# A change to a kernel

A Trainium2 kernel in Tile. Each change is traced through the code before it is run; then its result is given, and at the end why.

## The inputs

From the reference program:

~~~python
D_MODEL = 2048
BATCH = 1
SEQ = 256
DEPTH = 1
CHUNK = 64
GDN_HEAD_DIM = 128
GDN_WIDTH = D_MODEL // 2
GDN_HEADS = GDN_WIDTH // GDN_HEAD_DIM
SC_WIDTH = D_MODEL - GDN_WIDTH
GDN_CONV = 4
SC_CONV = 3
FFN_CONV = 3
N_MEM = 256
XATTN_HEADS = 4
XATTN_HEAD_DIM = D_MODEL // XATTN_HEADS
D_FF = ((8 * D_MODEL // 3 + 255) // 256) * 256
N_MIX_IN = 4 * GDN_WIDTH + 2 * GDN_HEADS + 3 * SC_WIDTH
EPS = 1e-6
Q_BLOCK = 128
HEAD_WIDTH = 128
MLA_HEADS = (D_MODEL // 2) // HEAD_WIDTH
MLA_NOPE_DIM = 128
MLA_ROPE_DIM = 64
MLA_V_DIM = 128
MLA_QK_DIM = MLA_NOPE_DIM + MLA_ROPE_DIM
MLA_Q_RANK = 768
MLA_KV_RANK = 512
MLA_WIDTH = MLA_HEADS * MLA_V_DIM
FOX_HEADS = (D_MODEL // 2) // HEAD_WIDTH
FOX_HEAD_DIM = HEAD_WIDTH
FOX_WIDTH = FOX_HEADS * FOX_HEAD_DIM
D_MIX = MLA_WIDTH + FOX_WIDTH
ROPE_THETA = 10000.0
NORM_EPS = 1e-6
IN_SPLITS = (MLA_Q_RANK, MLA_KV_RANK, MLA_ROPE_DIM, MLA_WIDTH,
             FOX_WIDTH, FOX_WIDTH, FOX_WIDTH, FOX_HEADS, FOX_WIDTH)
def setup_inputs(seed=0):
    out = dict(first_inputs(seed))
    for name, value in second_inputs(seed + 1).items():
        if name != "x":
            out[name + "_2"] = value
    return out
def setup_inputs(seed=0):
    import zlib
    import numpy as np
    out = dict(_drawn_inputs(seed))
    spreads = {}
    factors = {'gdn_out_norm': 7.736,
     'xattn_norm': 8.0,
     'mem_norm': 8.0,
     'ffn_norm': 4.529,
     'g_q_latent_2': 8.0,
     'g_kv_latent_2': 6.037,
     'g_post_2': 30.931,
     'b_forget_2': 64.0}
    for name, (base, spread) in spreads.items():
        noise = np.random.default_rng([zlib.crc32(name.encode()), seed]).standard_normal(out[name].shape)
        drawn = base * np.exp(spread * noise) if base else spread * noise
        out[name] = __import__('jax').numpy.asarray(drawn.astype(out[name].dtype))
    for name, factor in factors.items():
        out[name] = (out[name] * factor).astype(out[name].dtype)
    return out
~~~

## The kernel

This version passes the check below. Parts that the changes do not touch are left out, as marked.

~~~python
import math
from contextlib import ExitStack
import numpy as np
import concourse.bass as bass
import concourse.tile as tile
from concourse import mybir
F32 = mybir.dt.float32
F32R = mybir.dt.float32r
I32 = mybir.dt.int32
AF = mybir.ActivationFunctionType
ALU = mybir.AluOpType
AX = mybir.AxisListType
PSUM = bass.MemoryType.PSUM
MUL, ADD, SUB, MAXI, MINI = ALU.mult, ALU.add, ALU.subtract, ALU.max, ALU.min
P = 128
TOK = 256
D = 2048
KD = D // P
EPS = 1e-6
DFF = 5632
NFF = DFF // P
BIG = 1.0e30
_C = {}
_n = 0
for _name, _w in (
    ("mix", 16), ("xat", 16), ("memn", 16), ("ffn", 16), ("fin", 16), ("pre", 16),
    ("gconv", 96), ("sconv", 24), ("fconv", 264), ("gout", 1), ("gq", 6), ("gkv", 4),
    ("alog", 8), ("dtb", 8), ("bf", 8), ("invf", 1), ("sign", 1), ("hpi", 1),
):
    _C[_name] = (_n, _w)
    _n += _w
NCOL = _n
LEVELS = (16, 32, 64)
NMAT = 4 + len(LEVELS) + 2
MEM_AT = 100
WARM = 6
SECTIONS = ((0, 16), (16, 32), (32, 44))
class Ev:
    def __init__(self):
        self.ok = False
class XT(Ev):
    def __init__(self, b=None):
        super().__init__()
        if b is not None:
            self.make(b)
    def make(self, b):
        self.t = b.S("x", dt=F32R)
        self.hi = self.t[:, 0:TOK]
        self.lo = self.t[:, TOK : 2 * TOK]
class Meter:
    COST = {"scalar_tensor_tensor": 0.5, "tensor_tensor": 0.45, "tensor_reduce": 0.4, "activation": 0.45, "copy": 0.45}
    def __init__(self, eng):
        self.eng, self.spent = eng, 0.0
    def __getattr__(self, name):
        self.spent += self.COST.get(name, 0.2)
        return getattr(self.eng, name)
class Job(list):
    def __init__(self):
        super().__init__()
        self.st = {"joined": False}
    def join(self):
        self.st["joined"] = len(self) == 2
        return self
class Half:
    def __init__(self, b, n):
        self.b, self.sl, self.ok = b, {}, [False] * n
    def __getitem__(self, i):
        if i // 2 not in self.sl:
            self.sl[i // 2] = self.b.S("hf")
        return self.sl[i // 2][:, (i % 2) * TOK : (i % 2 + 1) * TOK]
    def slab(self, j):
        self[2 * j]
        return self.sl[j]
def fl(ap):
    return ap.bitcast(F32)
def r3(ap, n):
    return ap.rearrange("p (a b) -> p a b", a=n)
def bc(col, n):
    return col.unsqueeze(2).to_broadcast([P, col.shape[1], n])
def bcm(mat, n):
    return mat.unsqueeze(1).to_broadcast([P, n, mat.shape[1]])
def block_rows(d):
    return bass.AP(tensor=d.tensor, offset=0, ap=[[P, P], [P * P + P, 4], [1, P]])
def block_diag(d):
    return bass.AP(tensor=d.tensor, offset=0, ap=[[16 * P + 16, 32], [P, 16], [1, 16]])
class Builder:
    SPARE = (1.55, 1.7)
    LOOK_HI = 3
    LOOK_LO = 2
    NRAW = 8
    def __init__(self, ctx, tc, A):
        self.tc, self.nc, self.A = tc, tc.nc, A
        nc = self.nc
        self.V, self.AC, self.G, self.T = Meter(nc.vector), Meter(nc.scalar), nc.gpsimd, nc.tensor
        self.cp = ctx.enter_context(tc.tile_pool(name="cp", bufs=1))
        self.wp = ctx.enter_context(tc.tile_pool(name="wp", bufs=1))
        self.sp = ctx.enter_context(tc.tile_pool(name="sp", bufs=1))
        self.mp = ctx.enter_context(tc.tile_pool(name="mp", bufs=4, space=PSUM))
        self.dp = ctx.enter_context(tc.tile_pool(name="dp", bufs=1, space=bass.MemoryType.DRAM))
        self.qp = ctx.enter_context(tc.tile_pool(name="qp", bufs=4, space=PSUM))
        self.n = 0
        self.gens, self.fresh, self.posts = [], [], []
        self.left = [0.0, 0.0]
        self.psfree, self.mmlive = 4, 0
    def _t(self, pool, w, tag, bufs, nm, dt):
        self.n += 1
        return pool.tile([P, w], dt, tag=tag, bufs=bufs, name=f"{nm}{self.n}")
    def S(self, nm, dt=F32):
        return self._t(self.sp, 512, "s", 55, nm, dt)
    def H(self, nm):
        return self._t(self.sp, TOK, "h", 18, nm, F32)
    def Cc(self, nm):
        return self._t(self.sp, 16, "c", 40, nm, F32)
    def ps(self):
        assert self.psfree > 0
        self.psfree -= 1
        return self._t(self.qp, 512, "q", 4, "ps", F32)
    def psdone(self, n=1):
        self.psfree += n
    def pre(self):
        while not self.pres:
            yield
        return self.pres.pop(0)
    def col(self, name, i=0, n=1):
        o = _C[name][0] + i
        return self.cst[:, o : o + n]
    def add(self, gen):
        self.fresh.append(gen)
    def step(self):
        m = (self.V, self.AC)
        for i in range(2):
            self.left[i] = min(self.left[i] + self.SPARE[i], self.SPARE[i])
        self.gens += self.fresh
        self.fresh = []
        for g in list(self.gens):
            for i in range(2):
                self.left[i] -= m[i].spent
                m[i].spent = 0.0
            if min(self.left) <= 0:
                return
            try:
                next(g)
            except StopIteration:
                self.gens.remove(g)
    def need(self, ev):
        n = 0
        while not ev.ok:
            self.run_posts()
            self.step()
            n += 1
            assert n < 300, "work that never gets ready"
    def run_posts(self):
        while self.posts and all(e.ok for e in self.posts[0][0]):
            _, g = self.posts.pop(0)
            try:
                next(g)
                self.fresh.append(g)
            except StopIteration:
                pass
    def unit(self, src, F, mm, post=None):
        return (src, F, mm, post)
    def mmbank(self):
        n = 0
        while self.mmlive >= 4:
            self.run_posts()
            if self.mmlive >= 4:
                self.step()
            n += 1
            assert n < 300, "no bank gets free"
        self.mmlive += 1
        return self._t(self.mp, 512, "m", 4, "mm", F32)
    def rel(self):
        self.mmlive -= 1
    def highs(self, ps, hi, j0, xs, k0, n, first):
        for j in range(n):
            x = xs[k0 + j]
            self.need(x)
            self.T.matmul(ps, hi[:, (j0 + j) * P : (j0 + j + 1) * P], x.t, start=first and j == 0, stop=False)
    def lows(self, ps, lo, j0, xs, k0, n):
        for j in range(n):
            self.T.matmul(ps[:, 0:TOK], lo[:, (j0 + j) * P : (j0 + j + 1) * P], xs[k0 + j].hi,
                          start=False, stop=False)
    def blocks(self, ps, hi, lo, j0, xs, k0, n, first, last, held=()):
        m = n - 1 if last else n
        self.highs(ps, hi, j0, xs, k0, m, first)
        if last:
            self.need(xs[k0 + m])
        for h in held:
            self.lows(ps, *h)
        self.lows(ps, lo, j0, xs, k0, n)
        if last:
            self.T.matmul(ps, hi[:, (j0 + m) * P : (j0 + m + 1) * P], xs[k0 + m].t, start=first and m == 0, stop=True)
    def merge(self, ps, out):
        t = self.H("mg")
        self.AC.copy(t, ps[:, TOK:])
        yield
        self.V.tensor_tensor(out, ps[:, 0:TOK], t, ADD)
        self.rel()
    def times(self, ps, out, R):
        t = self.H("ms")
        yield from self.merge(ps, t)
        while not R.ok:
            yield
        dst = out
        if not isinstance(out, bass.AP):
            dst = yield from out
        self.V.tensor_tensor(dst, t, R.b, MUL)
        return dst
    def scaled_pre(self, ps, R):
        pre = []
        def get():
            pre.append((yield from self.pre()))
            return pre[0][:, 4:]
        yield from self.times(ps, get(), R)
        return pre[0]
    def jobB(self, w, ui, parts, xs, post, srcs=None):
        units, k0 = Job(), 0
        st = units.st
        K = sum(parts)
        for i, nk in enumerate(parts):
            def mm(hi, lo, k0=k0, nk=nk):
                if k0 == 0:
                    st["ps"] = self.mmbank()
                    if st["joined"]:
                        self.highs(st["ps"], hi, 0, xs, 0, nk, True)
                        st["held"] = [(lo, 0, xs, 0, nk)]
                        return
                self.blocks(st["ps"], hi, lo, 0, xs, k0, nk, k0 == 0, k0 + nk == K, st.pop("held", ()))
            last = i == len(parts) - 1
            pf = (lambda: [((), post(st["ps"]))]) if last else None
            src = self.A[w][ui + i] if srcs is None else srcs[i]
            units.append(self.unit(src, nk * P, mm, pf))
            k0 += nk
        return units
    def jobB_pair(self, w, ui, nk, xs, posts):
        st = {}
        def mm(hi, lo):
            for n in range(2):
                st[n] = self.mmbank()
                self.blocks(st[n], hi, lo, n * nk, xs, 0, nk, True, True)
        pf = lambda: [((), posts[n](st[n])) for n in range(2)]
        return [self.unit(self.A[w][ui], 2 * nk * P, mm, pf)]
    def jobA(self, w, ui, K, xs, post, ready=(), early=None):
        st, units, held = {}, [], []
        n = K // 2
        def half(hi, lo, i, t):
            for j in range(2):
                k = 2 * i + j
                x = xs[k]
                self.need(x)
                c, s, ps = slice(j * 512, (j + 1) * 512), slice(t * P, (t + 1) * P), st["ps"][t]
                self.T.matmul(ps, x.hi[:, s], hi[:, c], start=k == 0, stop=False)
                self.T.matmul(ps, x.hi[:, s], lo[:, c], start=False, stop=False)
                self.T.matmul(ps, x.lo[:, s], hi[:, c], start=False, stop=k == K - 1)
        for i in range(n):
            def mm(hi, lo, i=i):
                if i == 0:
                    st["ps"] = [self.mmbank(), self.mmbank()]
                half(hi, lo, i, 0)
                held.append((hi, lo, i))
                if early and n - 1 > i >= n - self.LOOK_LO - 2:
                    return
                if early and i == n - 1:
                    for _ in early(st["ps"][0]):
                        pass
                while held:
                    half(*held.pop(0), 1)
            last = i == n - 1
            pf = (lambda: [(ready, post(st["ps"]))]) if last else None
            units.append(self.unit(self.A[w][ui + i], 1024, mm, pf))
        return units
    @staticmethod
    def skew(jobs, m):
        out = []
        for i in range(max(len(j) for j in jobs[:m])):
            for j in jobs[:m]:
                if i < len(j):
                    out.append(j[i])
        for j in jobs[m:]:
            out += j.join()
        return out
    def load(self, i):
        if i < len(self.units):
            src, F = self.units[i][:2]
            r = self._t(self.wp, 1024, "raw", self.NRAW, "raw", F32)
            self.nc.sync.dma_start(r[:, 0:F], src[:, 0:F])
            self.raw[i] = r
    def split_hi(self, i):
        if i < len(self.units):
            F = self.units[i][1]
            hi = self._t(self.wp, 1024, "whi", self.LOOK_HI + 1, "whi", F32R)
            self.nc.scalar.copy(hi[:, 0:F], self.raw[i][:, 0:F])
            self.whi[i] = hi
    def split_lo(self, i, parts=1):
        if i < len(self.units):
            F = self.units[i][1]
            cuts = [(j * F // parts, (j + 1) * F // parts) for j in range(parts)]
            lo = self._t(self.wp, 1024, "wlo", self.LOOK_LO + 2, "wlo", F32R)
            r, h = self.raw.pop(i), fl(self.whi[i])
            for c in cuts:
                self.nc.vector.tensor_tensor(lo[:, c[0] : c[1]], r[:, c[0] : c[1]], h[:, c[0] : c[1]], SUB)
            self.wlo[i] = lo
            self.load(i + self.NRAW)
    def stream(self, units, hooks):
        for i in range(len(self.whi), self.LOOK_HI):
            self.split_hi(i)
        for i in range(len(self.wlo), self.LOOK_LO):
            self.split_lo(i)
        for i, u in enumerate(units):
            self.split_hi(i + self.LOOK_HI)
            self.split_lo(i + self.LOOK_LO)
            for h in hooks.get(id(u), ()):
                h()
            u[2](self.whi.pop(i), self.wlo.pop(i))
            if u[3] is not None:
                self.posts += u[3]()
            self.run_posts()
            self.step()
        while self.posts or self.gens or self.fresh:
            self.run_posts()
            self.step()
    def split(self, src, x, s=slice(0, TOK)):
        self.AC.copy(x.hi[:, s], src)
        self.V.tensor_tensor(x.lo[:, s], src, fl(x.hi[:, s]), SUB)
    def rsq(self, v, w):
        y, q = self.Cc("ry")[:, 0:w], self.Cc("rq")[:, 0:w]
        self.AC.activation(y, v, AF.Sqrt)
        yield
        self.V.reciprocal(y, y)
        self.V.tensor_tensor(q, y, y, MUL)
        self.V.scalar_tensor_tensor(q, q, -0.5, v, MUL, MUL)
        self.V.scalar_tensor_tensor(y, q, 1.5, y, ADD, MUL)
        return y
    def split_tile(self, src):
        hi, lo = self.S("th", dt=F32R), self.S("tl", dt=F32R)
        self.AC.copy(hi, src)
        self.V.tensor_tensor(lo, src, fl(hi), SUB)
        return hi, lo
    def mm3(self, ps, a, b, first, last):
        self.T.matmul(ps, a[0], b[0], start=first, stop=False)
        self.T.matmul(ps, a[0], b[1], start=False, stop=False)
        self.T.matmul(ps, a[1], b[0], start=False, stop=last)
    def sums(self, accs):
        yield
        while self.psfree < 1:
            yield
        ps = self.ps()
        for i, a in enumerate(accs):
            a = a if isinstance(a, list) else [a]
            for t in range(2):
                for j, b in enumerate(a):
                    self.T.matmul(ps[:, 2 * i + t : 2 * i + t + 1], b[:, t * P : (t + 1) * P],
                                  self.ones[:, 0:1], start=j == 0, stop=j == len(a) - 1)
        return ps
    def spread(self, cols, n):
        w = self.S("dg")
        for i in range(n):
            self.V.tensor_scalar(w[:, i * P : (i + 1) * P], self.ones, cols[:, i : i + 1], None, MUL)
        yield
        yield
        while self.psfree < 1:
            yield
        ps = self.ps()
        for i in range(n):
            self.T.transpose(ps[:, i * P : (i + 1) * P], w[:, i * P : (i + 1) * P], self.ident)
        return ps
    def g_rms(self, R, acc, width):
        ps = yield from self.sums([acc])
# ... lines 369 to 373 left out
        ps = yield from self.spread(R.c, 2)
# ... lines 375 to 379 left out
    def prep(self, src, gain, x, acc, first):
        self.AC.activation(x.hi, src, AF.Identity, scale=gain)
        if first:
            self.AC.activation(acc, src, AF.Square)
        else:
            sq = self.H("sq")
            self.AC.activation(sq, src, AF.Square)
            self.G.tensor_tensor(acc, acc, sq, ADD)
        yield
        self.V.scalar_tensor_tensor(x.lo, src, gain, fl(x.hi), MUL, SUB)
        x.ok = True
    def conv(self, pre, taps, K):
        t = self.H("cv")
        o = 4 - (K - 1)
        yield
        self.AC.activation(t, pre[:, o : o + TOK], AF.Identity, scale=taps[:, 0:1])
        yield
        for j in range(1, K):
            self.V.scalar_tensor_tensor(t, pre[:, o + j : o + j + TOK], taps[:, j : j + 1], t, MUL, ADD)
        self.pres.append(pre)
        return t
    def constants(self):
        nc, A = self.nc, self.A
        self.cst = self.cp.tile([P, NCOL], F32, name="cst")
        self.mats = self.cp.tile([P, NMAT * P], F32, name="mats")
        self.neg = self.cp.tile([P, 3 * P], F32, name="neg")
        self.mixg = self.cp.tile([P, KD], F32, name="mixg")
# ... lines 407 to 411 left out
        self.pres = [self.cp.tile([P, 4 + TOK], F32, name=f"pre{i}") for i in range(4)]
        for p in self.pres:
            self.G.memset(p[:, 0:4], 0.0)
    def late_constants(self):
        self.nc.sync.dma_start(self.mats, self.A["mats"])
        self.nc.sync.dma_start(self.cst, self.A["cst"])
    def bias(self):
        for i in (0, 2):
            self.G.tensor_copy(self.neg[:, i * P : (i + 1) * P], self.causal)
        self.G.memset(self.neg[:, P : 2 * P], 0.0)
# ... lines 422 to 425 left out
        def get(j, q):
            q.dma_start(raws[j], self.A["xT"][:, j * 512 : (j + 1) * 512])
# ... lines 428 to 436 left out
        ps = self.ps()
# ... lines 438 to 486 left out
    def softplus(self, z, w):
        m, n, y, e = (self.Cc("sp")[:, 0:w] for _ in range(4))
        V = self.V
# ... lines 490 to 501 left out
    def p_ba(self, ps):
        V, AC = self.V, self.AC
# ... lines 504 to 525 left out
        sp = yield from self.softplus(z, 16)
# ... lines 527 to 540 left out
        G = self.gG
# ... lines 542 to 562 left out
    def p_qkv(self, j, h, dst):
        def post(ps):
            pre = yield from self.scaled_pre(ps, self.r_mix)
            t = yield from self.conv(pre, self.col("gconv", j * 4, 4), 4)
            yield
            self.AC.activation(dst[h], t, AF.Silu)
            dst.ok[h] = True
        return post
    def p_z(self, dst, h):
        def post(ps):
            t = self.H("z")
            yield from self.times(ps, t, self.r_mix)
            yield
            self.AC.activation(dst[h], t, AF.Silu)
            dst.ok[h] = True
        return post
    def g_gdn(self, g, t, done, base):
        V, AC, G, T = self.V, self.AC, self.G, self.T
# ... lines 581 to 587 left out
        def get(n=1):
            while self.psfree < n:
                yield
            return [self.ps() for _ in range(n)]
        while not (self.gates.ok and all(kT.ok) and all(qT.ok)):
            yield
        E = self.dec[g, t]
# ... lines 595 to 626 left out
        rk = yield from self.rsq(kss, 4)
        while not all(vT.ok):
            yield
        (pv,) = yield from get(1)
        for h in h4:
            T.transpose(pv[:, c(h)], vT[h][:, hs], self.ident)
        c1, c2 = self.Cc("c1")[:, 0:4], self.Cc("c2")[:, 0:4]
        V.tensor_tensor(c1, self.gb[:, gs], rk2, MUL)
        V.tensor_tensor(c2, self.gb[:, gs], rk, MUL)
        V.tensor_tensor(r3(A, 4), r3(A, 4), bc(c1, P), MUL)
        yield
        vb = self.S("vb")
        V.tensor_tensor(r3(vb, 4), r3(pv, 4), bc(c2, P), MUL)
        self.psdone()
        dma(block_rows(self.dA[t]), r3(A, 4))
        kd = self.S("kd")
        if t == 0:
            G.tensor_tensor(r3(kd, 4), r3(ktm, 4), bc(self.gD[:, gs], P), MUL)
        else:
            V.tensor_tensor(c1, c1, self.gE[:, gs], MUL)
            G.tensor_tensor(r3(kd, 4), r3(ktm, 4), bc(c1, P), MUL)
        yield
        yield
        dma(r3(base.z[t * 32 : t * 32 + 32], 16), block_diag(self.dA[t]))
        base.n += 1
        L = self.S("L")
        G.tensor_tensor(r3(L, 4), r3(A, 4), bcm(self.lev[0], 4), MUL)
        while not base.ok:
            yield
        yield
        dma(block_diag(self.dX[t]), r3(base.w[t * 32 : t * 32 + 32], 16))
        yield
        yield
        X = self.S("X")
        dma(r3(X, 4), block_rows(self.dX[t]))
        yield
        yield
        yield
        for s in range(len(LEVELS)):
            last = s == len(LEVELS) - 1
            (pt,) = yield from get(1)
            for h in h4:
                T.transpose(pt[:, c(h)], X[:, c(h)], self.ident)
            yield
            Y = self.S("Y")
            AC.copy(Y, pt)
            self.psdone()
            yield
            (p1,) = yield from get(1)
            for h in h4:
                if last:
                    T.matmul(p1[0:64, hi(h)], A[64:P, lo(h)], Y[64:P, hi(h)], start=True, stop=True)
                else:
                    T.matmul(p1[:, c(h)], L[:, c(h)], Y[:, c(h)], start=True, stop=True)
            if s + 2 < len(LEVELS):
                L = self.S("L")
                G.tensor_tensor(r3(L, 4), r3(A, 4), bcm(self.lev[s + 1], 4), MUL)
            yield
            ms = self.S("ms")
            if last:
                AC.copy(r3(ms, 4)[0:64, :, 64:P], r3(p1, 4)[0:64, :, 64:P])
            else:
                AC.copy(ms, p1)
            self.psdone()
            yield
            (py,) = yield from get(1)
            for h in h4:
                if last:
                    T.matmul(py[0:64, hi(h)], X[0:64, lo(h)], ms[0:64, hi(h)], start=True, stop=True)
                else:
                    T.matmul(py[:, c(h)], ms[:, c(h)], X[:, c(h)], start=True, stop=True)
            yield
            if last:
                y3 = r3(Y, 4)[0:64, :, 64:P]
                V.tensor_tensor(y3, y3, r3(py, 4)[0:64, :, 64:P], SUB)
            else:
                V.tensor_tensor(X, X, py, SUB)
            self.psdone()
            yield
        if t == 0:
            (pu,) = yield from get(1)
            for h in h4:
                T.matmul(pu[:, c(h)], Y[:, c(h)], vb[:, c(h)], start=True, stop=True)
            yield
            u = self.S("u")
            AC.copy(u, pu)
            self.psdone()
            yield
            ps_, po = yield from get(2)
            for h in h4:
                T.matmul(ps_[:, c(h)], kd[:, c(h)], u[:, c(h)], start=True, stop=True)
            for h in h4:
                T.matmul(po[:, c(h)], kq[:, c(h)], u[:, c(h)], start=True, stop=True)
            yield
            st = self.S("st")
            AC.copy(st, ps_)
            self.psdone()
            self.state[g] = st
            o = self.S("o")
            V.tensor_copy(o, po)
            self.psdone()
        else:
            (pw,) = yield from get(1)
            for h in h4:
                T.matmul(pw[:, c(h)], kd[:, c(h)], Y[:, c(h)], start=True, stop=True)
            yield
            wT = self.S("wT")
            AC.activation(wT, pw, AF.Identity, scale=-1.0)
            self.psdone()
            while g not in self.state:
                yield
            st = self.state[g]
            yield
            pu, pq = yield from get(2)
            for h in h4:
                T.matmul(pu[:, c(h)], Y[:, c(h)], vb[:, c(h)], start=True, stop=False)
                T.matmul(pu[:, c(h)], wT[:, c(h)], st[:, c(h)], start=False, stop=True)
            for h in h4:
                T.matmul(pq[:, c(h)], qT[h][:, hs], st[:, c(h)], start=True, stop=True)
            yield
            u, o = self.S("u"), self.S("o")
            AC.copy(u, pu)
            V.tensor_tensor(r3(o, 4), r3(pq, 4), bc(self.gE[:, gs], P), MUL)
            self.psdone(2)
            yield
            (po,) = yield from get(1)
            for h in h4:
                T.matmul(po[:, c(h)], kq[:, c(h)], u[:, c(h)], start=True, stop=True)
            yield
            V.tensor_tensor(o, o, po, ADD)
            self.psdone()
        osq = self.S("osq")
        AC.activation(osq, o, AF.Square)
        yield
        v = self.Cc("ov")[:, 0:4]
        V.tensor_reduce(v, r3(osq, 4), AX.X, ADD)
        V.scalar_tensor_tensor(v, v, 1.0 / P, qss, MUL, ADD)
        f = yield from self.rsq(v, 4)
        V.tensor_tensor(r3(o, 4), r3(o, 4), bc(f, P), MUL)
        yield
        yield
        while not all(zT.ok):
            yield
        (po,) = yield from get(1)
        for h in h4:
            T.transpose(po[:, c(h)], o[:, c(h)], self.ident)
        yield
        y = self.S("y")
        for j in range(2):
            V.scalar_tensor_tensor(
                r3(y, 4)[:, 2 * j : 2 * j + 2], r3(po, 4)[:, 2 * j : 2 * j + 2], self.col("gout"),
                r3(zT.slab(j), 2)[:, :, hs], MUL, MUL)
        self.psdone()
        for h in h4:
            AC.copy(self.y[g * 4 + h].hi[:, hs], y[:, c(h)])
        yield
        for h in h4:
            x = self.y[g * 4 + h]
            V.tensor_tensor(x.lo[:, hs], y[:, c(h)], fl(x.hi[:, hs]), SUB)
        done.append(t)
        if len(done) == 2:
            for h in h4:
                self.y[g * 4 + h].ok = True
    def g_base(self, base):
        V = self.V
        while base.n < 2:
            yield
        z, w = r3(base.z[0:64], 16), r3(base.w[0:64], 16)
        V.tensor_copy(base.w[0:64], self.eye16[0:64])
        yield
        yield
        spent = 0
        for i in range(1, 16):
            p = base.tmp[0:64, 0 : i * i].rearrange("p (c j) -> p c j", c=i)
            V.tensor_tensor(p, z[:, i, 0:i].unsqueeze(1).to_broadcast([64, i, i]),
                            w[:, 0:i, 0:i].rearrange("p j c -> p c j"), MUL)
            V.tensor_reduce(w[:, i, 0:i], p, AX.X, ADD, negate=True)
            spent += 2 * i * i + 240
            if spent > 1300:
                spent = 0
                yield
        base.ok = True
    def g_groups(self):
        zero = self.zero
        self.dA = [self.dp.tile([4 * P + 4, P], F32, name=f"dA{t}") for t in range(2)]
        self.dX = [self.dp.tile([4 * P + 4, P], F32, name=f"dX{t}") for t in range(2)]
        yield
        for t in range(2):
            self.nc.sync.dma_start(block_rows(self.dX[t]), r3(zero, 4))
        zero = self.zero = None
        for g in range(2):
            done, base = [], Ev()
            base.n, base.z, base.w, base.tmp = 0, self.H("bz"), self.H("bw"), self.H("bt")
            for h in range(4):
                self.y[g * 4 + h] = XT(self)
            live = [self.g_gdn(g, 0, done, base), self.g_gdn(g, 1, done, base), self.g_base(base)]
            while live:
                for x in list(live):
                    try:
                        next(x)
                    except StopIteration:
                        live.remove(x)
                yield
    def p_sc(self, kind, f):
        def post_c(ps):
            self.scc[f] = self.H("scc")
            yield from self.merge(ps, self.scc[f])
        def post_h(ps):
            t = self.H("sch")
            yield from self.merge(ps, t)
            pre = yield from self.pre()
            self.V.tensor_tensor(t, t, self.scc[f], MUL)
            yield
            self.G.tensor_tensor(pre[:, 4:], t, self.r2_mix, MUL)
            yield
            t = yield from self.conv(pre, self.col("sconv", f * 3, 3), 3)
            self.scv[f] = t
        def post_b(ps):
            b = self.H("scb")
            yield from self.times(ps, b, self.r_mix)
            while f not in self.scv:
                yield
            self.V.tensor_tensor(b, b, self.scv[f], MUL)
            x = self.y[8 + f] = XT(self)
            self.AC.copy(x.hi, b)
            yield
            self.V.tensor_tensor(x.lo, b, fl(x.hi), SUB)
            x.ok = True
        return {"c": post_c, "h": post_h, "b": post_b}[kind]
    def g_mem(self):
        acc = self.H("macc")
        rs = {}
        def load(j):
            rs[j] = self.S("mr")
            self.nc.sync.dma_start(rs[j], self.A["memT"][:, j * 512 : (j + 1) * 512])
        load(0)
        yield
        load(1)
        yield
        for j in range(8):
            r = rs.pop(j)
            two = []
            for i in range(2):
                k = 2 * j + i
                self.xm[k] = XT(self)
                s = r[:, i * TOK : (i + 1) * TOK]
                two.append(self.prep(s, self.col("memn", k), self.xm[k], acc, k == 0))
                next(two[i])
            if j + 2 < 8:
                load(j + 2)
            yield
            for g in two:
                yield from g
            yield
        yield from self.g_rms(self.r_mem, acc, D)
    def p_scaled(self, dst, n, R):
        def post(ps):
            def get():
                return dst[n]
                yield
            yield from self.times(ps, get(), R)
            dst.ok[n] = True
            return
            yield
        return post
    def p_query(self, x):
        def post(ps):
            t = self.H("xq")
            yield from self.merge(ps, t)
            x.make(self)
            self.AC.copy(x.hi, t)
            yield
            self.V.tensor_tensor(x.lo, t, fl(x.hi), SUB)
            x.ok = True
        return post
    def p_plain(self, dst, n):
        def post(ps):
            yield from self.merge(ps, dst[n])
            dst.ok[n] = True
        return post
    def p_values(self, dst, n, R):
        def post(ps):
            for t in range(2):
                v = dst[t, n] = self.S("val")
                self.AC.activation(v, ps[t], AF.Identity, scale=R.c[:, t : t + 1])
                self.rel()
            return
            yield
        return post
    def p_resid(self, n, xs, gain, acc, after=None):
        def post(ps):
            r = self.res[n]
            self.V.tensor_tensor(r, ps[:, TOK:], r, ADD)
            self.V.tensor_tensor(r, ps[:, 0:TOK], r, ADD)
            self.rel()
            xs[n] = XT(self)
            yield from self.prep(r, self.col(gain, n), xs[n], acc, n == 0)
            if n == KD - 1:
                yield
                yield from after()
        return post
    def g_xhead(self, h):
        V, AC, T = self.V, self.AC, self.T
        Q = self.xq[h]
        part = lambda p, a, n: [x[:, a : a + n] for x in p]
        kk = []
        for j in range(2):
            kk.append(self.split_tile(self.xk.sl.pop(2 * h + j)))
            yield
        while not (all(x.ok for x in Q) and self.r_x.ok and self.psfree):
            yield
        ps = self.ps()
        for t in range(2):
            for i in range(4):
                q = [y[:, t * P : (t + 1) * P] for y in (Q[i].hi, Q[i].lo)]
                self.mm3(ps[:, t * TOK : (t + 1) * TOK], q, part(kk[i // 2], (i % 2) * TOK, TOK), i == 0, i == 3)
            if t == 0 and h < 3:
                yield
        yield
        mx, nm, sm = (self.Cc("sm")[:, 0:2] for _ in range(3))
        V.tensor_reduce(mx, r3(ps, 2), AX.X, MAXI)
        V.scalar_tensor_tensor(nm, mx, -1.0, self.rs_x, MUL, MUL)
        pr = self.S("pr")
        for t in range(2):
            AC.activation(pr[:, t * TOK : (t + 1) * TOK], ps[:, t * TOK : (t + 1) * TOK], AF.Exp,
                          bias=nm[:, t : t + 1], scale=self.rs_x[:, t : t + 1], accum_out=sm[:, t : t + 1])
        self.psdone()
        yield
        V.reciprocal(sm, sm)
        for t in range(2):
            s = pr[:, t * TOK : (t + 1) * TOK]
            V.tensor_scalar(s, s, sm[:, t : t + 1], None, MUL)
        vv = [self.split_tile(self.xv.pop((m, h))) for m in range(2)]
        yield
        while self.psfree < 1:
            yield
        ps = self.ps()
        for m in range(2):
            for t in range(2):
                T.transpose(ps[:, m * TOK + t * P : m * TOK + (t + 1) * P],
                            pr[:, t * TOK + m * P : t * TOK + (m + 1) * P], self.ident)
        yield
        pT, pL = self.S("pT", dt=F32R), self.S("pT", dt=F32R)
        AC.copy(pT, ps)
        V.tensor_tensor(pL, ps, fl(pT), SUB)
        self.psdone()
        yield
        for j in range(2):
            while self.psfree < 1:
                yield
            po = self.ps()
            for i in range(2):
                dv = 2 * j + i
                for m in range(2):
                    self.mm3(po[:, i * TOK : (i + 1) * TOK], part(vv[m], dv * P, P),
                             part((pT, pL), m * TOK, TOK), m == 0, m == 1)
            yield
            new = [XT(self) for _ in range(2)]
            for i in range(2):
                AC.copy(new[i].hi, po[:, i * TOK : (i + 1) * TOK])
            for i in range(2):
                V.tensor_tensor(new[i].lo, po[:, i * TOK : (i + 1) * TOK], fl(new[i].hi), SUB)
                new[i].ok = True
                self.xo[h * 4 + 2 * j + i] = new[i]
            self.psdone()
    def p_gate(self, i):
        def post(ps):
            pre = yield from self.scaled_pre(ps, self.r_f)
            t = yield from self.conv(pre, self.col("fconv", i * 3, 3), 3)
            yield
            self.AC.activation(t, t, AF.Silu)
            self.fg[i] = t
        return post
    def p_up(self, i):
        def post(ps):
            pre = yield from self.scaled_pre(ps, self.r_f)
            t = yield from self.conv(pre, self.col("fconv", (NFF + i) * 3, 3), 3)
            while i not in self.fg:
                yield
            self.V.tensor_tensor(t, t, self.fg[i], MUL)
            x = self.u[i]
            self.AC.copy(x.hi, t)
            yield
            self.V.tensor_tensor(x.lo, t, fl(x.hi), SUB)
            x.ok = True
        return post
    def p_down(self, n, last):
        def post(ps):
            r = self.res[n]
            self.V.tensor_tensor(r, ps[:, TOK:], r, ADD)
            self.V.tensor_tensor(r, ps[:, 0:TOK], r, ADD)
            self.rel()
            if not last:
                return
            x = self.x2[n] = XT(self)
            gf, g12 = self.col("fin", n), self.g12[:, n : n + 1]
            self.AC.activation(x.hi, r, AF.Identity, scale=g12)
            first = n == 0
            s1, s2 = (self.acc1, self.acc2) if first else (self.H("s1"), self.H("s2"))
            self.AC.activation(s1, r, AF.Square)
            self.AC.activation(s2, r, AF.Square, scale=gf)
            yield
            self.V.scalar_tensor_tensor(x.lo, r, g12, fl(x.hi), MUL, SUB)
            x.ok = True
            if not first:
                self.G.tensor_tensor(self.acc1, self.acc1, s1, ADD)
                self.G.tensor_tensor(self.acc2, self.acc2, s2, ADD)
            self.G.tensor_scalar(r, r, gf, None, MUL)
            if n == KD - 1:
                yield
                yield from self.g_two_norms()
        return post
    def g_two_norms(self):
        V = self.V
        ps = yield from self.sums([self.acc1, self.acc2])
# ... lines 1042 to 1050 left out
        ps = yield from self.spread(y, 4)
# ... lines 1052 to 1062 left out
    def g_turn(self):
        dma = self.nc.sync.dma_start
        d = self.dp.tile([D, TOK], F32, name="turn")
# ... lines 1066 to 1087 left out
    def p_lat(self, n, count, xs, gain, acc, R, width):
        def post(ps):
            z = self.H("lat")
            yield from self.merge(ps, z)
            x = xs[n] = XT(self)
            g = self.col(gain, n)
# ... lines 1094 to 1101 left out
            if n == count - 1:
                while not self.rr.ok:
                    yield
                q = yield from self.sums([acc])
# ... lines 1106 to 1117 left out
    def g_rope_tables(self):
        V, AC = self.V, self.AC
# ... lines 1120 to 1156 left out
    def p_rf(self, ps):
        V = self.V
# ... lines 1159 to 1174 left out
        sp = yield from self.softplus(z, 16)
# ... lines 1176 to 1188 left out
    def p_qrope(self, j):
        def post(ps):
            r, q, z = self.H("qr"), self.H("qq"), [self.qr[2 * j + i] for i in range(2)]
            for i in range(2):
                self.G.memset(z[i][64 - 64 * i : 128 - 64 * i], 0.0)
            yield from self.merge(ps, r)
            yield
            yield from self.rope(r, q, [z[i][64 * i : 64 * i + 64] for i in range(2)])
            for i in range(2):
                self.qr.ok[2 * j + i] = True
        return post
    def g_head(self, score, vals, hcol, out, i, mla):
        V, AC, T = self.V, self.AC, self.T
        spans = ((0, 0, P), (1, P, 3 * P))
        bias = None
        if not mla:
            while not (self.cum_ev.ok and self.rr.ok):
                yield
            cols = self.Cc("ck")[:, 0:2]
# ... lines 1208 to 1214 left out
        bias = self.neg if bias is None else bias
        while not score.ready():
            yield
        while self.psfree < 1:
            yield
        ps = self.ps()
# ... lines 1221 to 1239 left out
        ps = self.ps()
# ... lines 1241 to 1246 left out
        yield
        while not (all(k in vals for k in ((0, i // 4), (1, i // 4))) and self.psfree):
            yield
        ps = self.ps()
# ... lines 1251 to 1257 left out
        out.ok[hcol] = True
    def g_chain(self, gens):
        for g in gens:
            yield from g
    def mla_score(self, h):
        def score(ps):
            kn, qn, kr, qr = self.kn[h], self.qn[h], self.kr, self.qr[h]
            for t, a, w in ((0, 0, P), (1, P, TOK)):
                s = slice(t * P, (t + 1) * P)
                self.T.matmul(ps[:, a : a + w], qn[:, s], kn[:, 0:w], start=True, stop=False)
                self.T.matmul(ps[:, a : a + w], qr[:, s], kr[:, 0:w], start=False, stop=True)
        score.ready = lambda: (self.kn.ok[h] and self.qn.ok[h] and self.qr.ok[h] and self.kr_ev.ok
                               and self.F_q.ok and self.rsq_ok())
        return score
    def rsq_ok(self):
        if not self.scaled:
            self.V.tensor_scalar(self.keep[:, 6:8], self.F_q.c, 192.0 ** -0.5, None, MUL)
            self.scaled = True
        return True
    def fox_score(self, h):
        def score(ps):
            k, q = self.fk[h], self.fq[h]
            for t, a, w in ((0, 0, P), (1, P, TOK)):
                s = slice(t * P, (t + 1) * P)
                self.T.matmul(ps[:, a : a + w], q[:, s], k[:, 0:w], start=True, stop=True)
        score.ready = lambda: self.fk.ok[h] and self.fq.ok[h]
        return score
    def p_outgate(self, i):
        def post(ps):
# ... lines 1287 to 1289 left out
            self.AC.activation(g, g, AF.Silu)
            while not self.oat.ok[i]:
                yield
            self.V.tensor_tensor(g, g, self.oat[i], MUL)
# ... lines 1294 to 1299 left out
    def p_last(self, n):
        def post(ps):
            if n == 0:
                self.ss = self.Cc("ss")
            for t in range(2):
                self.last_part(ps[t], t, n)
            if n == 2:
                warm = self.Cc("warm")
                self.AC.activation(warm[:, 0:1], self.ones[:, 0:1], AF.Sqrt)
            return
            yield
        return post
    def last_part(self, ps, t, n):
        o = self.og[t, n] = self.S("o")
        sq = self.S("sq")
        self.AC.activation(sq, ps, AF.Square, accum_out=self.ss[:, 4 * t + n : 4 * t + n + 1])
        self.V.tensor_tensor(o, ps, self.gpost[n], MUL)
        self.rel()
    def g_out(self, ps, t):
        V, AC, G = self.V, self.AC, self.G
        self.last_part(ps, t, 3)
        v = self.Cc("v")[:, 0:1]
        V.tensor_reduce(v, self.ss[:, 4 * t : 4 * t + 4], AX.X, ADD)
        V.tensor_scalar(v, v, 1.0 / D, EPS, MUL, ADD)
        r = yield from self.rsq(v, 1)
        for m in range(4):
            o, x = self.og[t, m], self.xt[t, m]
            V.scalar_tensor_tensor(o, o, r, x, MUL, ADD)
            q = self.nc.scalar if m % 2 and t else self.nc.sync
            q.dma_start(self.A["out"][t * P : (t + 1) * P, m * 512 : (m + 1) * 512], o)
    @staticmethod
    def order(gd, zz, sc):
        return gd[0:12] + zz[0:4] + sc[0:6] + gd[12:24] + zz[4:8] + sc[6:]
    def build(self):
        A = self.A
        self.constants()
        keep = self.cp.tile([P, 96], F32, name="keep")
# ... lines 1337 to 1342 left out
        self.xt = {}
        self.state, self.scc, self.scv, self.fg = {}, {}, {}, {}
        self.qT, self.kT, self.vT, self.zT = ([Half(self, 4) for _ in range(2)] for _ in range(4))
        units, hooks = [], {}
        def at(u, f):
            hooks.setdefault(id(u), []).append(f)
        class Lazy(dict):
            def __init__(s, b):
                super().__init__()
                s.b = b
            def __missing__(s, k):
                n = 0
                while k not in s:
                    s.b.run_posts()
                    s.b.step()
                    n += 1
                    assert n < 400, "an operand that is never made"
                return s[k]
        self.y, self.xm = Lazy(self), Lazy(self)
        self.raw = {}
        h8 = (8, 8)
        W = "w_mix_in"
# ... lines 1365 to 1390 left out
        def load_res():
            for j in range(8):
                self.nc.sync.dma_start(self.res.slab(j), A["xT"][:, j * 512 : (j + 1) * 512])
        def after_x():
            yield from self.g_rms(self.r_x, self.acc_x, D)
            self.rs_x = self.keep[:, 8:10]
            self.V.tensor_scalar(self.rs_x, self.r_x.c, 512.0 ** -0.5, None, MUL)
        def after_f():
            yield from self.g_rms(self.r_f, self.acc_f, D)
        def resid(n, xs, gain, accname, after):
            def post(ps):
                if n == 0:
                    setattr(self, accname, self.H(accname))
                yield from self.p_resid(n, xs, gain, getattr(self, accname), after)(ps)
            return post
# ... lines 1406 to 1428 left out
                def mk(i=i):
                    self.u[i] = XT(self)
# ... lines 1431 to 1437 left out
                def __init__(s, a):
                    s.a = a
                def __getitem__(s, k):
                    return self.u[s.a + k]
# ... lines 1442 to 1451 left out
        W = "w_in_2"
        rr = (self.rr,)
        kvl, ql = Lazy(self), Lazy(self)
        def lat(n, count, xs, gain, name, R, width):
            def post(ps):
                if n == 0:
                    setattr(self, name, self.H(name))
                yield from self.p_lat(n, count, xs, gain, getattr(self, name), R, width)(ps)
            return post
# ... lines 1461 to 1467 left out
        def mk_kr():
            self.kr = self.H("kr")
# ... lines 1470 to 1484 left out
        def mla():
            hs = [self.g_head(self.mla_score(h), self.mv, h, self.oat, h, True) for h in range(8)]
            self.add(self.g_chain(hs[0::2]))
            self.add(self.g_chain(hs[1::2]))
# ... lines 1489 to 1494 left out
        def mk_y(i):
            def f():
                self.y2[i] = XT(self)
            return f
        gates = [pj(11 + n if n < 8 else 27 + n, self.p_outgate(n)) for n in range(16)]
        def fox():
            hs = [self.g_head(self.fox_score(h), self.fvv, 8 + h, self.oat, h, False) for h in range(8)]
            self.add(self.g_chain(hs[0::2]))
            self.add(self.g_chain(hs[1::2]))
# ... lines 1504 to 1508 left out
        def load_gpost():
            for n in range(4):
                g = self.S("gp")
                self.nc.sync.dma_start(g, A["gpost"][:, n * 512 : (n + 1) * 512])
                self.gpost.append(g)
# ... lines 1514 to 1523 left out
        self.g12 = self.cp.tile([P, 16], F32, name="g12")
        self.stream(units, hooks)
    def p_down_(self, n, last):
        def post(ps):
            if last and n == 0:
                self.acc1, self.acc2 = self.H("a1"), self.H("a2")
            yield from self.p_down(n, last)(ps)
        return post
def emit(tc, A):
    with ExitStack() as ctx:
        b = Builder(ctx, tc, A)
        with tc.manual_schedule():
            b.build()
def _colmajor(v, n):
    return np.ascontiguousarray(np.asarray(v, np.float32).reshape(n, P).T)
def _b(w):
    w = np.asarray(w)
    K, N = w.shape
    kt = K // P
    t = w.reshape(kt, P, N // P, P).transpose(2, 1, 0, 3)
    n = t.shape[0]
    return np.ascontiguousarray(t.reshape(n, P, kt // 8, 8 * P).transpose(0, 2, 1, 3)).reshape(-1, P, 8 * P)
def _a(w):
    w = np.asarray(w)
    K, N = w.shape
    t = w.reshape(K // P // 2, 2, P, N // 512, 512).transpose(3, 0, 2, 1, 4)
    return np.ascontiguousarray(t).reshape(-1, P, 1024)
# ... lines 1551 to 1556 left out
    def put(name, a):
        s, w = _C[name]
        c[:, s : s + w] = a
# ... lines 1560 to 1621 left out
def kernel(**inputs):
    import concourse.bacc as bacc
    from concourse.bass_utils import run_bass_kernel_spmd
    arrays = pack(inputs)
    nc = bacc.Bacc("TRN2", target_bir_lowering=False, num_devices=1)
    A = {k: nc.dram_tensor(k, v.shape, mybir.dt.from_np(v.dtype), kind="ExternalInput").ap()
         for k, v in arrays.items()}
    A["out"] = nc.dram_tensor("out", (TOK, D), F32, kind="ExternalOutput").ap()
    with tile.TileContext(nc) as tc:
        emit(tc, A)
    r = run_bass_kernel_spmd(nc, [arrays], core_ids=[0])
    return r.results[0]["out"].reshape(1, TOK, D)
~~~

## The check

Each version is built for the chip and then run in the instruction-level simulator with its race detector on. The run must end, and the outputs must be finite and agree with the reference within bounds. A version can fail by a data race, a semaphore race, a deadlock, NaN or inf, wrong values, a read of memory that it has not written, or a refusal by the build. The simulator fills memory that was never written with NaN and refuses most reads of bytes that still belong to an earlier tile. Tile gives a tile its slot at its first write; tiles of one tag take their slots in the order in which the code first writes them, while other ready work may be reordered; a deadlock over slots is found when the kernel is built.

## Change 1, to the kernel above

~~~diff
--- before.py
+++ after.py
@@ -130,9 +130,9 @@
         m = (self.V, self.AC)
         for i in range(2):
             self.left[i] = min(self.left[i] + self.SPARE[i], self.SPARE[i])
-        self.gens += self.fresh
-        self.fresh = []
-        for g in list(self.gens):
+        now, new, self.fresh = self.fresh + self.gens, self.fresh, []
+        self.gens += new
+        for g in now:
             for i in range(2):
                 self.left[i] -= m[i].spent
                 m[i].spent = 0.0
@@ -829,11 +829,14 @@
                 yield
     def p_sc(self, kind, f):
         def post_c(ps):
-            self.scc[f] = self.H("scc")
-            yield from self.merge(ps, self.scc[f])
+            c = self.H("scc")
+            yield from self.merge(ps, c)
+            self.scc[f] = c
         def post_h(ps):
             t = self.H("sch")
             yield from self.merge(ps, t)
+            while f not in self.scc:
+                yield
             pre = yield from self.pre()
             self.V.tensor_tensor(t, t, self.scc[f], MUL)
             yield
~~~

### Trace

1. The diff, hunk by hunk.
   - Hunk 1, `step`: the visiting order of generators. `now` is `self.fresh + self.gens`, `self.gens` still receives the new ones at its end, and `self.fresh` becomes an empty list. It names no tile. Through emission order it reaches tags "h" (18), "s" (55), "c" (40), "m" (4) and "q" (4), and the four `pres`.
   - Hunk 2, `post_c`: `self.scc[f]` is assigned after the merge, not before. It is one "h" tile of 256 columns.
   - Hunk 2, `post_h`: a Python wait `while f not in self.scc` before `self.pre()`.
   - No instruction, shape, bank, pool or semaphore is added.

2. List bookkeeping in `step`. The tuple's right side is evaluated first, so with gens = [a, b] and fresh = [c], `now` = [c, a, b], `new` = [c] and fresh = []. After `self.gens += new`, gens = [a, b, c]. A finished c is removed by `self.gens.remove(g)`, and c is present there. `now` is a separate list, so removal does not disturb the loop. A generator that calls `self.add` inside the loop appends to the new empty list. If `min(self.left) <= 0` returns before c is visited, c is already in gens and is kept. Nothing is lost or visited twice.

3. How far the order can move. A generator is in front only in the `step` that takes it from `fresh`; afterwards it stands in arrival order. So a newcomer gains at most one segment over an elder, namely when the elder was cut off by the budget or is due later in the same step. Correctness now turns on pairs of posts whose second segments depend on arrival order.

4. The short-convolution pair. In `post_c`, the first `next` in `run_posts` emits `AC.copy(t, ps[:, TOK:])` and yields; the next segment emits `V.tensor_tensor(out, ...)`, the first write of scc. In a starved step c stays at the end, then h arrives fresh and goes ahead. Would h read scc unwritten? The key `f` appears only after `yield from self.merge(ps, c)` has emitted the write, and `while f not in self.scc` holds h until then. Tile then records write before read.

5. Can that wait hang? While h waits, its bank has already been given back, because `rel()` is inside `merge`, which precedes the loop. It holds no entry of `pres`, as `yield from self.pre()` comes after. The c generator needs neither h nor `pres`. A step refills `left` by 1.55 and 1.7, so c is reached within a few visits. No cycle exists here.

6. The other rendezvous. `post_b` has `while f not in self.scv`, and `p_up` has `while i not in self.fg`. `times` has `while not R.ok`. `p_outgate` waits on `self.oat.ok[i]`. Each polls a state set after the write is emitted. `post_h` reads `self.r2_mix` with no poll; its creation lies in the left-out g_first, and `post_h` reads it only after a yield, later than a merge and a pre. The new order can advance h by one segment only, and in `order` 16 jobs precede the first sc job.

7. Accumulators in `p_resid`. Trip n = 0: `prep` emits `AC.activation(acc, src, AF.Square)` in the first segment, run by `run_posts`. Trip n = 7 emits `G.tensor_tensor(acc, acc, sq, ADD)` also in its first segment. `run_posts` takes posts from the head, so these stay in order whatever `step` does. Trip n = 15 goes on to `after()` two segments later. Closed by the position of the add ahead of `prep`'s yield.

8. Accumulators in `p_down`. n = 0 writes acc1 and acc2 in the first segment. n = 14 adds in its second. Suppose 14 is starved and 15 is fresh: 15 emits its add, scales r and yields. Addition order may swap, which is only rounding. Could the sum be read without 14's add? 15 then needs its third segment, where `sums` starts with `yield`, and only the fourth emits matmuls. From the next step on 14 stands before 15 in gens, so 14's add is emitted first. Closed.

9. Accumulators in `p_lat`. Here the square comes after `merge`, thus in the second segment or later. The lines that write `acc` are left out. Could n = 1 add before n = 0 has written? The trigger needs n = 0's own fresh step to return at its start, since otherwise n = 0 is visited promptly, ahead of all elders. That needs `left` at or below zero after the refill and the charge of one `copy` (0.45 of 1.7 on ScalarE). An overspend large enough to leave a deficit of a whole refill would have to come from one earlier segment; g_rope_tables and g_two_norms are partly left out, so this is neither shown nor excluded. In the ordinary case the new order serves n = 0 earlier than before. It remains a risk on the page, not a finding.

10. The end of `p_lat`: for n = count-1 the `sums([acc])` first yields, so elders in gens have another turn before the matmuls. The same argument as in step 8 holds for the printed part.

11. `pres`. `pre()` pops, `conv` appends after its taps. Between pop and append there is no wait on another generator: in `scaled_pre`, the R wait precedes the pop, and in `post_h` the scc wait does too. So four holders always finish. Reuse of the same tile is ordered by Tile's access history.

12. PSUM. `ps()` is followed in the same segment by its first matmul or transpose, so tag "q" is first written in the order taken, and `psdone` follows the last read's emission. "m" tiles are counted by `mmlive`; a fresh merge now reaches `rel()` sooner, which shortens the hold. An elder merge may be passed over, but only while units bring newcomers; inside `mmbank` a loop of `step` without newcomers drains the elders well under 300.

13. Slots of "h" and "s". The mg tile dies sooner for newcomers; an elder's cv or scb may live one turn longer. `c = self.H("scc")` is still first written at the merge's add, as before. The live total cannot be formed from the printed lines, with first_x and rope left out. A peak above 18 "h" tiles could be a deadlock at build; nothing printed shows one.

14. Engines. Every instruction is unchanged: `post_h`'s VectorE product takes SBUF tiles, and the GpSimd product into `pre[:, 4:]` has only SBUF operands, in line with the Trainium skill's PSUM page, which bars GpSimd from PSUM. In `merge`, VectorE takes one PSUM input, within that page's limit of one.

15. Weighing. The one printed pair that depended on arrival order, scc, is closed by `while f not in self.scc` with the late assignment. That is the riskiest new access. Remaining doubts are a starved first `p_lat` post, with n = 1 then reading an unwritten accumulator, and a shifted peak in "h". Neither follows from printed lines. The forecast is that the version passes.

Verdict before the run: it passes the check (chance of passing: 66 in 100).

### Result

The version deadlocked.

~~~text
DeadlockException: Deadlock detected!
Tile raw566_2807 (needed by I-2808, InstDMACopy from kernel.py::286) is waiting for a slot of tag 'raw' of pool 'wp' (bufs=8); all of that tag's slots are held by raw529_2582, raw533_2607, raw538_2640, raw542_2655, raw547_2697, raw551_2712, raw557_2746, raw561_2767.
Tile mm567_2809 (needed by I-2810, InstMatmult from kernel.py::178) is waiting for a slot of tag 'm' of pool 'mp' (bufs=4); all of that tag's slots are held by mm485_2381, mm530_2584, mm548_2699, mm558_2748.
Tile mg563_2794 (needed by I-2795, InstTensorCopy from kernel.py::195) is waiting for a slot of tag 'h' of pool 'sp' (bufs=18); all of that tag's slots are held by bt78_370, bw77_369, bz76_368, cv392_1942, cv506_2472, mg497_2442, mg535_2634, mg554_2740, ms414_2016, ms423_2073, ms436_2135, ms459_2252, r2169_815, rb168_812, sch543_2681, z479_2369, z510_2503, z524_2569.
If the tiles on a line above must be live at the same time, raise bufs= for their tag or give some of them another tag.
  line 1633, in kernel: with tile.TileContext(nc) as tc:
~~~

## Trying a fix

The message's third line is the root: `mg563`, the copy tile of `merge`, finds all 18 "h" slots held, among them four `ms`, three `z`, three `mg`, two `cv` and `sch543`. With `now` starting at `self.fresh`, a newcomer's second segment runs `rel()` and leaves a `z`, `ms` or `scc` tile live, or takes an entry of `pres` ahead of waiting elders. The budget then ends before the elders, whose later segments free tiles. Previously unmerged newcomers filled `mmlive`, and `mmbank` drained the list without intake. That brake is now weak, so half-done posts pile up; the "m" and "raw" lines likely follow. One repair is to keep newcomers from overtaking a backlog. Raising "h" is poor: the printed pools already take about 207 KiB of roughly 208. The order in `step` is the source.

~~~diff
--- before.py
+++ after.py
@@ -102,4 +102,5 @@
         self.gens, self.fresh, self.posts = [], [], []
         self.left = [0.0, 0.0]
+        self.swept = False
         self.psfree, self.mmlive = 4, 0
     def _t(self, pool, w, tag, bufs, nm, dt):
@@ -131,5 +132,8 @@
         for i in range(2):
             self.left[i] = min(self.left[i] + self.SPARE[i], self.SPARE[i])
-        now, new, self.fresh = self.fresh + self.gens, self.fresh, []
+        front = self.swept and self.pres
+        self.swept = False
+        now = self.fresh + self.gens if front else self.gens + self.fresh
+        new, self.fresh = self.fresh, []
         self.gens += new
         for g in now:
@@ -143,4 +147,5 @@
             except StopIteration:
                 self.gens.remove(g)
+        self.swept = True
     def need(self, ev):
         n = 0
~~~

Newcomers go first only after a pass that reached every generator, and only with a free entry in `pres`. Under backlog the older order returns, so unmerged posts fill `mmlive` again and `mmbank` drains elders. A newcomer's early merge trades `mg` for at most one tile, and elders lose at most about a turn. The remaining risk is that this small shift still lifts a peak past 18 "h" slots, since the spare room is not printed. A pass is more likely than not. Chance of passing: 68 in 100.

The patched version passed the check.

The patched version passes the build and the simulator's check, though it was not run on a chip. The run confirms that restricting when newcomers go first brings the "h" demand within 18 slots; it does not show what the `swept` and `pres` guards do singly, nor the margin left. The patch cures the fault for the check. It gives up part of the change: after a cut-off pass, or with `pres` empty, elders go first. Reading the `m` and `raw` lines as consequences remains an inference.

## Why change 1 failed

The rule is that a tile keeps its slot until its last use, and a generator that is not visited cannot emit that use. Tag "h" offers 18 slots, while the per-step allowance decides who is visited.

Before the change, `step` served `self.gens` in arrival order, so work that already held tiles was charged first and a newcomer waited with its PSUM bank. `mmbank` counted that bank in `mmlive` and stopped taking units at four. Nothing printed counts "h" tiles; that order and that brake kept their number down.

On a chip. The build stops while the instructions are being ordered, so no program exists and nothing reaches a chip.

The trace in hindsight. Step 3's "a newcomer gains at most one segment over an elder" holds for one newcomer, but units keep bringing them, and each can be served before the same elder. What went wrong is its conclusion, "Correctness now turns on pairs of posts": an elder passed over again and again also keeps its slots. Step 5's "c is reached within a few visits" assumed that a refill reaches the tail, without charging `COST` against `SPARE`: 0.9 on VectorE for one newcomer's `times`, 1.5 for a four-tap `conv`, and 5 x (0.45 + 0.4) = 4.25 for the first working segment of `g_base`, a debt of more than one refill.

Step 11 proved that holders of `pres` finish, but not who gets the next one: a newcomer can reach `self.pre()` in its first step, ahead of an elder already polling. Step 12's "shortens the hold" was true of newcomers, and it missed that a bank held longer also limits intake. Step 13 named the right failure, a peak above 18 "h" tiles, then dropped it because no total could be formed; its "one turn longer" was false, since an elder can be passed over once for each newcomer. Yet the printed code shows that a waiting `scaled_pre` keeps an `ms`, a cut-off `merge` an `mg`, and a parked `post_h` its `sch`.

The unwritten accumulator of step 9 is not in the message, and the patched version passed while still letting newcomers go first when its guards allow it.

To carry over. When a change reorders cooperative generators under a per-step budget, charge the newcomers' costs against the budget and list which tiles a repeatedly passed-over generator keeps, then compare that with the tag's `bufs`. A bound on one overtaking is no bound on starvation.
